# A change to a kernel

A Trainium2 kernel in raw Bass. Each change is traced through the code before it is run; then its result is given, and at the end why.

## The inputs

From the reference program:

~~~python
D_MODEL = 1024
BATCH = 1
SEQ = 512
DEPTH = 2
DEC_BATCH = 8
DEC_SEQ = 8
PAST_LEN = 4096
PAGE_SIZE = 128
H_RET = 4
DK_RET = D_MODEL // 8
DV_RET = D_MODEL // 4
D_RET_QK = H_RET * DK_RET
D_RET_V = H_RET * DV_RET
RET_CHUNK = 128
ROPE_BASE = 10000.0
D_LRU = D_MODEL
N_LRU_BLOCKS = 8
LRU_BLOCK = D_LRU // N_LRU_BLOCKS
CONV_W = 4
RG_C = 8.0
D_FF = 4 * D_MODEL
NORM_EPS = 1e-6
GN_EPS = 1e-5
D_IN = 2 * D_RET_QK + 2 * D_RET_V + 2 * D_LRU + 2 * D_MODEL
kernel_name = 'hybrid_retention_rglru_adaln_step'
_drawn_inputs = setup_inputs
def setup_inputs(seed: int = 0) -> dict:
    key = jax.random.key(seed)
    ks = jax.random.split(key, 32)
    f32 = jnp.float32
    def nrm(k, shape, scale):
        return jax.random.normal(k, shape, f32) * scale
    u = jax.random.uniform(ks[20], (DEPTH, D_LRU), f32, 0.9, 0.999)
    a0 = u ** (1.0 / RG_C)
    lru_lambda = jnp.log(a0) - jnp.log1p(-a0)
    return {
        'x_prompt': nrm(ks[0], (BATCH, SEQ, D_MODEL), 1.0),
        'x_sample': nrm(ks[1], (DEC_BATCH, DEC_SEQ, D_MODEL), 1.0),
        'c_prompt': nrm(ks[2], (BATCH, D_MODEL), 1.0),
        'c_sample': nrm(ks[3], (DEC_BATCH, D_MODEL), 1.0),
        'state_ret': nrm(ks[4], (DEPTH, DEC_BATCH, H_RET, DK_RET, DV_RET), 0.5),
        'state_lru': nrm(ks[5], (DEPTH, DEC_BATCH, D_LRU), 0.5),
        'state_conv': nrm(ks[6], (DEPTH, DEC_BATCH, CONV_W - 1, D_LRU), 1.0),
        'w_ada': nrm(ks[7], (DEPTH, D_MODEL, 6 * D_MODEL), 0.5 * D_MODEL ** -0.5),
        'b_ada': nrm(ks[8], (DEPTH, 6 * D_MODEL), 0.01),
        'norm1_g': 1.0 + nrm(ks[9], (DEPTH, D_MODEL), 0.02),
        'norm2_g': 1.0 + nrm(ks[10], (DEPTH, D_MODEL), 0.02),
        'w_in': nrm(ks[11], (DEPTH, D_MODEL, D_IN), D_MODEL ** -0.5),
        'w_proj_ret': nrm(ks[12], (DEPTH, D_RET_V, D_MODEL), D_RET_V ** -0.5),
        'w_proj_lru': nrm(ks[13], (DEPTH, D_LRU, D_MODEL), D_LRU ** -0.5),
        'w_out': nrm(ks[14], (DEPTH, D_MODEL, D_MODEL), D_MODEL ** -0.5),
        'conv_w': nrm(ks[15], (DEPTH, CONV_W, D_LRU), CONV_W ** -0.5),
        'conv_b': nrm(ks[16], (DEPTH, D_LRU), 0.01),
        'w_rg_a': nrm(ks[17], (DEPTH, N_LRU_BLOCKS, LRU_BLOCK, LRU_BLOCK), LRU_BLOCK ** -0.5),
        'b_rg_a': nrm(ks[18], (DEPTH, D_LRU), 0.01),
        'w_rg_x': nrm(ks[19], (DEPTH, N_LRU_BLOCKS, LRU_BLOCK, LRU_BLOCK), LRU_BLOCK ** -0.5),
        'b_rg_x': nrm(ks[21], (DEPTH, D_LRU), 0.01),
        'lru_lambda': lru_lambda,
        'w_mlp1': nrm(ks[22], (DEPTH, D_MODEL, D_FF), D_MODEL ** -0.5),
        'w_mlp2': nrm(ks[23], (DEPTH, D_FF, D_MODEL), D_FF ** -0.5),
        'final_g': 1.0 + nrm(ks[24], (D_MODEL,), 0.02),
    }
def setup_inputs(seed=0):
    import zlib
    import numpy as np
    out = dict(_drawn_inputs(seed))
    spreads = {}
    factors = {'norm2_g': 4.523, 'b_rg_a': 38.392, 'b_rg_x': 8.0, 'final_g': 8.224}
    for name, (base, spread) in spreads.items():
        noise = np.random.default_rng([zlib.crc32(name.encode()), seed]).standard_normal(out[name].shape)
        drawn = base * np.exp(spread * noise) if base else spread * noise
        out[name] = __import__('jax').numpy.asarray(drawn.astype(out[name].dtype))
    for name, factor in factors.items():
        out[name] = (out[name] * factor).astype(out[name].dtype)
    return out
~~~

## The kernel

This version passes the check below. Parts that the changes do not touch are left out, as marked.

~~~python
from contextlib import ExitStack
import numpy as np
import concourse.bass as bass
from concourse import mybir
F32 = mybir.dt.float32
F32R = mybir.dt.float32r
ALU = mybir.AluOpType
ACT = mybir.ActivationFunctionType
DM, SEQ, DEPTH, DB, DS, PAST = 1024, 512, 2, 8, 8, 4096
HEADS, DK, DV, CHUNK = 4, 128, 256, 128
NORM_EPS, GN_EPS, DEC_W = 1e-6, 1e-5, 4
KT = DM // 128
COLS = 32
HALVES = 64
HALF_P, HALF_S = SEQ // 2, DB * DS // 2
HALF = HALF_P + HALF_S
TOK = 2 * HALF
GROUPS = 1 + DB
ADA_COLS = 6 * DM
ADA_GROUPS = ADA_COLS // 512
# ... lines 21 to 29 stand in the diff
TAPS = STRIP - PAD
AT_Q, AT_K, AT_V = 0, 4, 8
AT_MA, AT_G, AT_XL, AT_GL, AT_RET, AT_MB, AT_LRU, AT_OUT = (16 + 8 * n for n in range(8))
AT_MLP = AT_OUT + 8
QUARTERS = 4
LAYER_TILES = AT_MLP + QUARTERS * 16
STREAM = DEPTH * LAYER_TILES + 4
# ... lines 37 to 46 left out
class Chain:
    def __init__(self, eng, sem, base):
        self.eng, self.sem, self.base, self.n = eng, sem, base, 0
    def link(self, ins, carry=None):
# ... lines 51 to 53 left out
        if carry is not None:
# ... lines 55 to 61 left out
def build(nc, stream, ada_in, x_in, c_in, small_in, fg_in, h0_in, conv_in, wrg_in, state_in, const_in,
          y_out, ret_p_out, lru_out, conv_out, ret_s_out):
    ctx = ExitStack()
    with ctx:
        at = [(nc.sbuf_base + 31) // 32 * 32]
        def place(name, shape, dt=F32, offset=None):
            size = int(np.prod(shape[1:])) * 4
            if offset is None:
                offset = at[0]
                at[0] += (size + 31) // 32 * 32
                assert at[0] <= nc.sbuf_usable_end, (name, at[0])
            t = nc.alloc_sbuf_tensor_at(name, shape, dt, offset=offset)
            offs[name] = offset
            return t
        offs = {}
# ... lines 77 to 80 left out
        h_hi = place("h_hi", [128, KT, TOK], F32R)
# ... lines 82 to 86 left out
        o_t = place("o_t", [128, KT, TOK], F32, offs["b_hi"])
        tmp = place("tmp", [128, 8, TOK])
        side = place("side", [128, 2, 672])
        v_tok = place("v_tok", [128, SEQ // 128, DM], F32, offs["tmp"])
        v_s = place("v_s", [128, DM], F32, offs["side"])
        lo = offs["b_lo"]
        ada_raw = [place(f"ada_raw{n}", [128, 1024], F32, offs["mix"] + n * 4096) for n in range(4)]
        ada_row = place("ada_row", [128, 512], F32, offs["mix"] + 4 * 4096)
        two_raw = [place(f"two_raw{n}", [128, 1024], F32, at_byte) for n, at_byte in
# ... lines 96 to 101 stand in the diff
        p_m = place("p_m", [128, 2, CHUNK], F32, lo + 4096)
        kd_p = place("kd_p", [128, 2, DK], F32, lo + 5120)
        k_st = place("k_st", [128, 2, 2, CHUNK], F32, lo + 6144)
        q_st = place("q_st", [128, 2, 2, CHUNK], F32, lo + 8192)
        s_s = place("s_s", [128, 2, DB, DV], F32, lo)
        k_ss = place("k_ss", [128, NB_S], F32, lo + 16640)
        on_s = place("on_s", [128, DV], F32, lo + 16896)
        wrg = place("wrg", [128, 2, 256])
        taps = place("taps", [128, STRIP])
        kd_s = place("kd_s", [128, DB // 2, DK], F32, offs["taps"])
# ... lines 112 to 114 left out
        small = place("small", [128, DEPTH, NSMALL])
        fg = place("fg", [128, KT])
        lru_c = place("lru_c", [128, DEPTH * KT, GROUPS])
        conv_c = place("conv_c", [128, DEPTH * KT, GROUPS, 3])
        ada = place("ada", [128, 6 * KT, GROUPS])
        ada_sum = place("ada_sum", [128, KT, GROUPS])
        scale1 = place("scale1", [128, KT, GROUPS])
        scale2 = place("scale2", [128, KT, GROUPS])
        c_act = place("c_act", [128, KT, COLS + PAIR])
        sp_pos = place("sp_pos", [128, DEPTH * KT])
        sp_neg = place("sp_neg", [128, DEPTH * KT])
        half_ba = place("half_ba", [128, DEPTH * KT])
        half_bx = place("half_bx", [128, DEPTH * KT])
# ... lines 128 to 145 left out
        misc = ctx.enter_context(nc.psum_tensor("misc", [128, 4, 512], F32))
        def sem(name):
            return ctx.enter_context(nc.semaphore(name))
        raw_loaded = [sem(f"raw_loaded{n}") for n in range(4)]
        h_split, l_split, tile_done, acc_free = sem("h_split"), sem("l_split"), sem("tile_done"), sem("acc_free")
        small_loaded, const_loaded = sem("small_loaded"), sem("const_loaded")
        params_loaded, setup_act, setup_dve = sem("params_loaded"), sem("setup_act"), sem("setup_dve")
        c_loaded = sem("c_loaded")
        x_loaded, tables_loaded, act_squares = sem("x_loaded"), sem("tables_loaded"), sem("act_squares")
# ... lines 155 to 160 stand in the diff
        rstd_ready, xn_ready, h_rounded, h_ready = sem("rstd_ready"), sem("xn_ready"), sem("h_rounded"), sem("h_ready")
        qk_ready, v_turned, v_ready = sem("qk_ready"), sem("v_turned"), sem("v_ready")
        ma_ready = sem("ma_ready")
        stage_ready, scores_ready, masked_ready = sem("stage_ready"), sem("scores_ready"), sem("masked_ready")
        o_ready, s_ready, mv_ready, gstd_ready, norm_chain = sem("o_ready"), sem("s_ready"), sem("mv_ready"), sem("gstd_ready"), sem("norm_chain")
        on_ready, on_turned, o_t_ready, ret_p_stored = sem("on_ready"), sem("on_turned"), sem("o_t_ready"), sem("ret_p_stored")
# ... lines 167 to 180 left out
        gate_chain, x_mixed, x_mlp = sem("gate_chain"), sem("x_mixed"), sem("x_mlp")
# ... lines 182 to 187 left out
        start_at_1 = {
            "dve": (x_mlp, x_mixed, qk_ready, conv_kept, lru_u_ready, scans_done, y_ready, gelu_ready, s_ready),
# ... lines 190 to 205 left out
        def _(sp):
            def load(t, slot):
                sp.dma_start(raw[:, slot, :], stream[bass.ds(t, 1)].rearrange("o p n -> (o p) n")).then_inc(raw_loaded[slot], 16)
            def load_range(lay, first, count):
                with sp.Fori(0, count // 4) as i:
                    for j in range(4):
                        sp.wait_ge(l_split, lay * LAYER_TILES + i * 4 + (first + j + 1))
                        load(lay * LAYER_TILES + i * 4 + (first + j + 4), j)
            def load_ada(n, before):
# ... lines 215 to 231 stand in the diff
            for lay in range(DEPTH):
# ... lines 233 to 259 stand in the diff
                sp.wait_ge(y_done if m < 6 else y_rest, m + 1 if m < 6 else m - 5)
                sp.dma_start(y_out[:, m, :], tmp[:, m, :]).then_inc(stored, 16)
        @block.scalar
        def _(act):
            A = nc.scalar.activation
            for one_more in start_at_1["act"]:
# ... lines 266 to 280 left out
            A(e_neg, tmp[:, 3, 0:16], ACT.Exp, scale=-1.0).then_inc(setup_act, 1)
# ... lines 282 to 295 left out
            def ada_row_out(p):
                act.wait_ge(ada_used, p * 8 + 8)
                A(ada_row[:], misc[:, 2 + p % 2, :], ACT.Copy).then_inc(ada_copied, 1)
            def ada_sum_out(p):
                act.wait_ge(ada_turned, p + 1)
                act.wait_ge(ada_ready, p + 2)
                pair = misc[:, 2 + p % 2, 0:384].rearrange("p (q c) -> p q c", q=4)[:, :, 0:2 * PAIR].rearrange("p q (g c) -> p g q c", g=2)
                A(ada_sum[:].rearrange("p (g q) c -> p g q c", g=2), pair[:, :, :, 0:GROUPS], ACT.Copy).then_inc(ada_out_ready, 1)
# ... lines 304 to 309 left out
            def scale_tile(m, scale):
                A(prompt(one(tmp, m)), prompt(one(x, m)), ACT.Identity, scale=column(scale, m)).then_inc(scaled, 1)
            def load_root_table():
                A(gstd[:, 0:1], eps_n[:], ACT.Sqrt)
            def high(n, shift_at):
                for m in range(KT):
                    act.wait_ge(xn_ready, n * 9 + (m + 2 if n and m else m + 1))
                    A(prompt(one(h_hi, m)), prompt(one(tmp, m)), ACT.Identity, bias=column(ada, m + shift_at)).then_inc(h_rounded, 1)
# ... lines 318 to 330 stand in the diff
                    for m in range(0, KT, 2):
                        A(qk[:, m, :], x[:, m, :], ACT.Square).then_inc(act_squares, 1)
                    ada_row_out(0)
                    load_root_table()
                    ada_sum_out(0)
                    act.wait_ge(scales_ready, 1)
                    for m in range(KT):
                        if m == 4:
                            norm_std(0)
                        scale_tile(m, scale1)
                    ada_row_out(1)
                    ada_sum_out(1)
# ... lines 343 to 351 stand in the diff
                        elif t % 4 == 1:
                            ada_sum_out(p)
                for t in range(AT_V):
                    split_h(lay, AT_Q, 0, t)
                    ada_between(t)
                for j in range(8):
# ... lines 358 to 429 left out
                def lru_gates(m, slot):
# ... lines 431 to 435 left out
                    A(t0, misc[:, 0:2, 0:HALF], ACT.Tanh, bias=col(half_ba), scale=0.5)
                    A(t1, misc[:, 2:4, 0:HALF], ACT.Tanh, bias=col(half_bx), scale=0.5).then_inc(gates_read, 1)
# ... lines 438 to 440 left out
                    A(t2, t0, ACT.Tanh, scale=col(sp_pos))
                    A(t3, t0, ACT.Exp, scale=col(sp_neg)).then_inc(a_ready, 1)
                    act.wait_ge(e_ready, lm + 1)
                    A(t0, t0, ACT.Sqrt, scale=0.25).then_inc(e_root, 1)
                def gelu(t):
                    act.wait_ge(cube_ready, lay * 8 + (t + 1))
                    A(side[:, t % 2, 0:TOK], side[:, t % 2, 0:TOK], ACT.Tanh, scale=0.7978845608028654).then_inc(gelu_tanh, 1)
# ... lines 448 to 472 left out
                act.wait_ge(scales_ready, 2 * lay + 2)
                for m in range(KT):
                    split_h(lay, AT_OUT, 0, m)
                    if m:
                        act.wait_ge(x_mixed, lay * 8 + m + 1)
                        scale_tile(m - 1, scale2)
# ... lines 479 to 490 stand in the diff
                        ada_in_mlp(qt, m)
                        act.wait_ge(u_ready, lay * 32 + qt * 8 + m + 1)
                        A(one(b_hi, m), tmp[:, 2 + m % 2, :].rearrange("p (a b) -> p a b", a=2), ACT.Copy).then_inc(u_rounded, 1)
                    if qt == QUARTERS - 1 and lay == 0:
                        act.wait_ge(scales_ready, 2 * lay + 3)
                    for m in range(8):
                        split_h(lay, AT_MLP + 8, qt * 4, m)
                        ada_in_mlp(qt, 8 + m)
                        if qt == QUARTERS - 1 and m:
                            act.wait_ge(x_mlp, lay * 32 + qt * 8 + m + 1)
                            if lay == 0:
                                scale_tile(m - 1, scale1)
                            else:
                                A(tmp[:, m - 1, :], x[:, m - 1, :], ACT.Identity, scale=fg[:, m - 1:m]).then_inc(scaled, 1)
                            if m == 5:
                                load_root_table()
                act.wait_ge(x_mlp, lay * 32 + 32 + 1)
            square_last(2 * DEPTH)
            A(tmp[:, KT - 1, :], x[:, KT - 1, :], ACT.Identity, scale=fg[:, KT - 1:KT]).then_inc(scaled, 1)
            norm_std(2 * DEPTH)
            act.wait_ge(spread, 2 * DEPTH + 1)
            A(qk[:, 1, :].rearrange("p (a b) -> p a b", a=2), misc[:, 0:2, 0:HALF], ACT.Copy).then_inc(spread_kept, 1)
            act.wait_ge(y_ready, DEPTH * 8 + 1)
            act.wait_ge(conv_kept, DEPTH * 8 + 1)
# ... lines 515 to 520 left out
            for j in range(2):
                act.wait_ge(wrg_loaded[j], 16 * (DEPTH * KT // 2 + 1))
# ... lines 523 to 525 left out
        def _(dve):
# ... lines 527 to 576 left out
            def scale_samples(n, source, scale):
                V.tensor_tensor(by_sample(tmp), by_sample(source), to_samples(scale), ALU.mult).then_inc(s_scaled, 1)
            def shift_samples(shift_at):
                V.tensor_tensor(by_sample(tmp), by_sample(tmp), to_samples(ada[:, shift_at:shift_at + KT, :]), ALU.add).then_inc(xn_ready, 1)
            def low(n, shift_at):
                dve.wait_ge(h_rounded, n * 9 + 2)
                V.tensor_tensor(samples(h_lo), samples(tmp), samples(h_hi).bitcast(F32), ALU.subtract).then_inc(h_ready, 1)
                for m in range(KT):
                    dve.wait_ge(h_rounded, n * 9 + (m + 2 if m else 1))
                    V.scalar_tensor_tensor(prompt(one(h_lo, m)), prompt(one(tmp, m)), column(ada, m + shift_at), prompt(one(h_hi, m)).bitcast(F32),
                                           ALU.add, ALU.subtract).then_inc(h_ready, 1)
            def norm(n, scale, shift_at):
                scale_samples(n, x, scale)
                if n == 0:
                    first_split(1)
                root(n)
                dve.wait_ge(s_scaled, 2 * n + 1)
                dve.wait_ge(spread, n + 1)
                V.tensor_tensor(samples(tmp), samples(tmp), spread_s.unsqueeze(1).to_broadcast([128, KT, 2, HALF_S]), ALU.mult).then_inc(s_scaled, 1)
                for m in range(KT):
                    dve.wait_ge(scaled, n * KT + m + 1)
# ... lines 598 to 605 stand in the diff
                carry(dve)
                def gains(lay, scale, seg, g_at):
                    gb = small[:, bass.ds(lay, 1), g_at:g_at + KT].rearrange("p o k -> p (o k)").unsqueeze(2).to_broadcast([128, KT, GROUPS])
                    V.scalar_tensor_tensor(scale[:], ada[:, seg * KT:(seg + 1) * KT, :], 1.0, gb, ALU.add, ALU.mult).then_inc(scales_ready, 1)
                if lay == 0:
                    first_split(0)
                    dve.wait_ge(ada_ready, 1 + 2)
                    gains(lay, scale1, 1, S_G1)
                    dve.wait_ge(scales_ready, 1)
                    norm(0, scale1, 0)
                    dve.wait_ge(tables_loaded, 16)
                    dve.wait_ge(params_loaded, 16 * 3)
                else:
                    norm(2, scale1, 0)
# ... lines 620 to 667 left out
                with dve.Fori(0, 2) as i:
                    for j in range(4):
# ... lines 670 to 690 left out
                        for half in range(2):
                            pair = 2 * half + j % 2
                            s = s_s[:, e, 2 * pair:2 * pair + 2, :].rearrange("p b n -> p (b n)")
# ... lines 694 to 812 left out
                def gated_add(j, m, gate_at, base, signal, left):
                    dve.wait_ge(signal, left + 1)
                    a = acc[j % 2][:, :, 0:HALF]
                    gate = ada[:, bass.ds(m + gate_at, 1), 0:1].rearrange("p o q -> p (o q)")
                    gs = ada[:, bass.ds(m + gate_at, 1), 1:GROUPS].rearrange("p o (a b) -> p (o a) b", a=2).unsqueeze(3).to_broadcast([128, 2, 4, DS])
                    V.scalar_tensor_tensor(prompt(one(x, m)), prompt(a), gate, prompt(one(x, m)), ALU.mult, ALU.add)
                    ts = x_part[:, j % 2, :]
                    V.tensor_tensor(ts.rearrange("p (a b t) -> p a b t", a=2, t=DS), sample(a).rearrange("p a (b t) -> p a b t", t=DS), gs, ALU.mult).then_inc(acc_free, 1)
# ... lines 821 to 827 stand in the diff
                        done(lay, AT_OUT, i, j)
                        gated_add(j, i * 4 + j, 2 * KT, lambda: copied(lay, AT_OUT, i, j), x_mixed, lay * 8 + i * 4 + max(j - 1, 0))
                        split_l(lay, AT_OUT, i, j)
                dve.wait_ge(x_mixed, lay * 8 + KT + 1)
                dve.wait_ge(scales_ready, lay * 2 + 2)
                norm(2 * lay + 1, scale2, 3 * KT)
                for qt in range(QUARTERS):
                    with dve.Fori(0, 2) as i:
                        for j in range(4):
                            n, m = lay * 32 + qt * 8 + i * 4 + j, i * 4 + j
                            done(lay, AT_MLP, qt * 4 + i, j)
                            V.tensor_scalar(tmp[:, j % 2, :].rearrange("p (a b) -> p a b", a=2), acc[j % 2][:, :, 0:HALF], 0.0, None, ALU.max).then_inc(acc_free, 1)
                            split_l(lay, AT_MLP, qt * 4 + i, j)
# ... lines 841 to 852 stand in the diff
            root(2 * DEPTH)
            dve.wait_ge(spread_kept, 1)
            halves = lambda row: row.rearrange("p (a b) -> p a b", a=2)
            for m in range(6):
                dve.wait_ge(scaled, 2 * DEPTH * KT + m + 1)
                V.tensor_tensor(halves(tmp[:, m, :]), halves(tmp[:, m, :]), misc[:, 0:2, 0:HALF], ALU.mult).then_inc(y_done, 1)
        @block.gpsimd
        def _(pool):
            G = nc.gpsimd
            def sum_squares(wait, chain, between=None):
                for m in range(KT - 1):
                    if m == 5 and between is not None:
                        between()
                    wait(m)
                    if m == 0:
                        G.tensor_tensor(qk[:, 0, :], x[:, m, :], x[:, m, :], ALU.mult).then_inc(square_chain, 1)
                        continue
                    G.tensor_tensor(qk[:, 1, :], x[:, m, :], x[:, m, :], ALU.mult).then_inc(square_chain, 1)
                    pool.wait_ge(square_chain, chain + m * 2)
# ... lines 872 to 878 stand in the diff
            pool.sem_inc(ada_ready, 2)
            for one_more in start_at_1["pool"]:
                pool.sem_inc(one_more, 1)
# ... lines 882 to 894 stand in the diff
                        pool.wait_ge(qk_ready, lay * 8 + 8 + 1)
                        pool.wait_ge(o_ready, lay * 8 + i * 4 + max(c - 1, 0) + 1)
                        cols = slice((c // 2) * HALF + (c % 2) * CHUNK, (c // 2) * HALF + (c % 2) * CHUNK + CHUNK)
                        for e in range(2):
                            h = i * 2 + e
                            G.tensor_copy(k_st[:, c % 2, e, :], qk[:, bass.ds(h + 4, 1), cols].rearrange("p o t -> p (o t)"))
# ... lines 901 to 928 left out
                        G.tensor_tensor(arg, g, g, ALU.mult).then_inc(cube_chain, 1)
                        pool.wait_ge(cube_chain, n * 2 + 1)
                        carry(pool)
                        G.tensor_scalar(arg, arg, 0.044715, 1.0, ALU.mult, ALU.add).then_inc(cube_chain, 1)
                        pool.wait_ge(cube_chain, n * 2 + 2)
                        G.tensor_tensor(arg, arg, g, ALU.mult).then_inc(cube_ready, 1)
# ... lines 935 to 954 stand in the diff
                G.tensor_tensor(tmp[:, m, :], tmp[:, m, :], qk[:, 1, :], ALU.mult).then_inc(y_rest, 1)
        @block.tensor
        def _(pe):
            M = nc.tensor.matmul
            for one_more in start_at_1["pe"]:
                pe.sem_inc(one_more, 1)
            def stream_tile(lay, off, i, j, rhs_hi, rhs_lo, ready=None):
                pe.wait_ge(l_split, lay * LAYER_TILES + i * 4 + (off + j + 1))
                pe.wait_ge(acc_free, lay * LAYER_TILES + i * 4 + (off + j + 1))
                for k in range(KT):
                    if ready is not None:
# ... lines 966 to 988 left out
            def spread_root(n):
                pe.wait_ge(rstd_ready, n + 1)
                for h in range(2):
                    rows, _ = strips_of(h)
                    last = M(misc[:, h, 0:HALF], pick[rows, :], rstd[rows, :], start=True, stop=True)
                last.then_inc(spread, 1)
# ... lines 995 to 1002 left out
            def first_pair(lay, off, n):
                pe.wait_ge(l_split, lay * LAYER_TILES + off + 2)
                pe.wait_ge(acc_free, lay * LAYER_TILES + off + 2)
                for j in range(2):
                    for k in range(KT):
                        if j == 0:
                            pe.wait_ge(h_rounded, n * 9 + k + 2)
                        for w in (weight_h, weight_l):
                            for half in range(2):
                                M(acc[j][:, half, 0:HALF], w[:, j, k * 128:(k + 1) * 128], h_hi[:, k, half * HALF:(half + 1) * HALF], start=(k == 0 and w is weight_h), stop=False)
                for j in range(2):
                    for k in range(KT):
                        if j == 0:
                            pe.wait_ge(h_ready, n * 9 + k + 2)
                        for half in range(2):
                            last = M(acc[j][:, half, 0:HALF], weight_h[:, j, k * 128:(k + 1) * 128], h_lo[:, k, half * HALF:(half + 1) * HALF], start=False, stop=(k == KT - 1))
# ... lines 1019 to 1025 stand in the diff
                    for j in range(4):
                        pe.wait_ge(loaded[j], loads * 16 + 16)
                        for kk in range(2):
                            k = 2 * j + kk
                            cols = slice(COLS * (k % 4), COLS * (k % 4 + 1))
# ... lines 1031 to 1048 stand in the diff
                    turn(0)
                    first_mean()
                    ada_group(2, 0, first_raw[2], first_loaded[2])
                    spread_root(0)
# ... lines 1053 to 1064 stand in the diff
                for t in range(2, AT_V):
                    stream_tile(lay, AT_Q, 0, t, h_hi, h_lo)
                    ada_between(t)
                def turn_v(n, j):
                    pe.wait_ge(acc_free, n[0] + (j + 3))
                    pe.wait_ge(v_ready, n[1] + j + 1)
                    src = o_t[:, 2 + j % 2, :]
# ... lines 1072 to 1075 left out
                for j in range(8):
                    stream_tile(lay, AT_V, 0, j, h_hi, h_lo)
# ... lines 1078 to 1090 left out
                for i in range(2):
                    for c in range(4):
# ... lines 1093 to 1099 left out
                        stream_tile(lay, AT_MA, lay * 0, 4 * i + c, h_hi, h_lo)
# ... lines 1101 to 1133 left out
                for i in range(2):
                    for j in range(4):
# ... lines 1136 to 1140 left out
                        stream_tile(lay, AT_G, i, j, h_hi, h_lo)
# ... lines 1142 to 1155 left out
                plain(lay, AT_XL, h_hi, h_lo)
                def gates(m, slot, turn):
                    n = lay * 8 + m
                    if turn == 1:
                        pe.wait_ge(conv_kept, n + 1 + 1)
                    pe.wait_ge(wrg_loaded[slot], lay * 64 + i * 16 + 16 * turn)
# ... lines 1162 to 1169 left out
                with pe.Fori(0, 2) as i:
                    for j in range(4):
                        if j % 2 == 0:
                            gates(i * 2 + j // 2, j // 2, 1)
                        stream_tile(lay, AT_GL, i, j, h_hi, h_lo)
                with pe.Fori(0, 2) as i:
                    for j in range(4):
                        if j % 2 == 0:
                            gates(i * 2 + (4 + j // 2), j // 2, 3)
                        stream_tile(lay, AT_RET, i, j, b_hi, b_lo, b_parts(o_split, lay * 8 + 1) if j == 0 else None)
# ... lines 1180 to 1191 stand in the diff
                    for m in range(0 if qt else 2, 8):
                        stream_tile(lay, AT_MLP, qt * 4, m, h_hi, h_lo)
                        ada_in_mlp(qt, m)
                    for m in range(8):
                        stream_tile(lay, AT_MLP + 8, qt * 4, m, b_hi, b_lo, b_parts(u_split, lay * 32 + qt * 8) if m in (0, 4) else None)
                        ada_in_mlp(qt, 8 + m)
            mean_square(2 * DEPTH)
            spread_root(2 * DEPTH)
def constants():
    t = np.zeros((128, NCONST), np.float32)
    def put(name, value):
        a, b = _off[name]
        value = np.asarray(value, np.float32)
        t[:value.shape[0], a:b] = value.reshape(value.shape[0], -1)
    half = DK // 2
    inv = np.float32(10000.0) ** (-np.arange(half, dtype=np.float32) / np.float32(half))
    pos_p = np.arange(SEQ, dtype=np.float32).reshape(2, HALF_P)
    pos_s = np.tile(np.float32(PAST) + np.arange(DS, dtype=np.float32), DB).reshape(2, HALF_S)
    pos = np.concatenate([pos_p, pos_s], axis=1)
    ang = (pos[None] * inv[:, None, None]).astype(np.float32).astype(np.float64)
    put("cos", np.concatenate([np.cos(ang)] * 2))
    put("sin", np.concatenate([np.sin(ang), -np.sin(ang)]))
    log_g = np.log1p(-np.exp2(-5.0 - np.arange(HEADS)))
    idx, ids = np.arange(CHUNK), np.arange(DS)
    q = np.concatenate([np.exp((idx + 1.0)[None] * log_g[:, None]), np.exp((ids + 1.0)[None] * log_g[:, None])], axis=1)
# ... lines 1217 to 1234 left out
def tiles(w):
    return w.reshape(KT, 128, -1, 128).transpose(2, 1, 0, 3).reshape(-1, 128, 1024)
def ada_tiles(w):
    return w.reshape(4, 2, 128, ADA_GROUPS, 512).transpose(3, 0, 2, 1, 4).reshape(-1, 128, 1024)
def per_feature(a):
    a = np.moveaxis(a, -1, 0)
    return np.ascontiguousarray(np.moveaxis(a.reshape((KT, 128) + a.shape[1:]), 0, 1))
def behind_prompt(a):
    return np.ascontiguousarray(np.concatenate([np.zeros_like(a[:, :, :1]), a], axis=2))
def kernel(**inputs):
# ... lines 1245 to 1248 left out
    for l in range(DEPTH):
        z = a["w_in"][l]
        cut = lambda lo, hi: tiles(z[:, lo:hi])
        w += [cut(0, 2048), cut(5120, 6144), cut(2048, 3072), cut(3072, 4096), cut(4096, 5120),
              tiles(a["w_proj_ret"][l]), cut(6144, 7168), tiles(a["w_proj_lru"][l]), tiles(a["w_out"][l])]
        w1, w2 = tiles(a["w_mlp1"][l]), a["w_mlp2"][l]
# ... lines 1255 to 1261 stand in the diff
    small = np.concatenate([
        a["b_ada"].reshape(DEPTH, 48, 128), a["norm1_g"].reshape(DEPTH, KT, 128), a["norm2_g"].reshape(DEPTH, KT, 128),
        a["conv_w"].reshape(DEPTH, DEC_W * KT, 128)] + [a[n].reshape(DEPTH, KT, 128) for n in ("conv_b", "b_rg_a", "b_rg_x", "lru_lambda")], axis=1)
    w_rg = np.concatenate([a["w_rg_a"], a["w_rg_x"]], axis=3).reshape(DEPTH * KT, 128, 256)
    arrays = {
        "stream": stream,
        "ada_in": w_ada,
        "x_in": np.ascontiguousarray(np.concatenate([xp, xs], axis=3).reshape(128, KT, TOK)),
        "c_in": np.ascontiguousarray(per_feature(np.concatenate([a["c_prompt"], a["c_sample"]])).reshape(128, KT * GROUPS)),
        "small_in": np.ascontiguousarray(small.transpose(2, 0, 1)),
        "fg_in": np.ascontiguousarray(a["final_g"].reshape(KT, 128).T),
        "h0_in": behind_prompt(a["state_lru"].reshape(DEPTH, DB, KT, 128).transpose(3, 0, 2, 1).reshape(128, DEPTH * KT, DB)),
        "conv_in": behind_prompt(a["state_conv"].reshape(DEPTH, DB, 3, KT, 128).transpose(4, 0, 3, 1, 2).reshape(128, DEPTH * KT, DB, 3)),
        "wrg_in": np.concatenate([w_rg, w_rg[:2]]),
# ... lines 1276 to 1278 left out
    outs = {
        "y_out": (128, KT, TOK), "ret_p_out": (DEPTH * HEADS, DK, DV), "lru_out": (128, DEPTH * KT, GROUPS),
        "conv_out": (128, DEPTH * KT, GROUPS, 3), "ret_s_out": (DEPTH, DB, HEADS, DK, DV),
# ... lines 1282 to 1287 left out
    y = np.asarray(r["y_out"]).reshape(128, KT, 2, HALF)
    rows = lambda t: t.transpose(2, 3, 1, 0).reshape(-1, DM)
    lru = np.asarray(r["lru_out"]).reshape(128, DEPTH, KT, GROUPS).transpose(1, 3, 2, 0).reshape(DEPTH, GROUPS, DM)
    conv = np.asarray(r["conv_out"]).reshape(128, DEPTH, KT, GROUPS, 3).transpose(1, 3, 4, 2, 0).reshape(DEPTH, GROUPS, 3, DM)
    return (rows(y[..., :HALF_P]).reshape(1, SEQ, DM), rows(y[..., HALF_P:]).reshape(DB, DS, DM),
            np.asarray(r["ret_p_out"]).reshape(DEPTH, 1, HEADS, DK, DV), lru[:, :1], conv[:, :1],
            np.asarray(r["ret_s_out"]), lru[:, 1:], conv[:, 1:])
~~~

## The check

Each version is built for the chip and then run in the instruction-level simulator with its race detector on. The run must end, and the outputs must be finite and agree with the reference within bounds. A version can fail by a data race, a semaphore race, a deadlock, NaN or inf, wrong values, a read of memory that it has not written, or a refusal by the build. The simulator fills memory that was never written with NaN and refuses most reads of bytes that still belong to an earlier tile.

## Change 1, to the kernel above

~~~diff
--- before.py
+++ after.py
@@ -21,9 +21,10 @@
 ADA_PROLOGUE = 4
 ADA_PAIRS = ADA_GROUPS // 2
 PAIR = 16
-ADA_JOINT = ADA_GROUPS - 2
-ADA_SHIFT = 1 - ADA_PROLOGUE
-ADA_NEXT = 8
+ADA_ORDER = ((0, 1), (0, 0), (0, 2), (0, 4), (0, 3), (0, 5), (1, 1), (1, 0), (1, 2), (1, 4), (1, 3), (1, 5))
+ADA_JOINT = {1: 8, 2: 16, 3: 20}
+ADA_MLP = 12
+NORM_SHIFT = [ADA_ORDER.index(pair) + 1 for pair in ((0, 0), (0, 3), (1, 0), (1, 3))]
 NB_S = DB * DS
 PAD = DEC_W - 1
 STRIP = PAD + SEQ + DB * (PAD + DS)
@@ -96,6 +97,7 @@
                    enumerate([offs["qk"] + 2 * TOK * 4 + q * 4096 for q in range(3)] + [offs["side"]])]
         first_raw = [ada_raw] + [[place(f"first_raw{g}_{q}", [128, 1024], F32, offs[home] + q * 4096) for q in range(4)]
                                  for g, home in ((1, "b_hi"), (2, "b_lo"), (3, "h_lo"))]
+        third_raw = [place(f"third_raw{q}", [128, 1024], F32, offs["h_hi"] + q * 4096) for q in range(4)]
         x_part = place("x_part", [128, 2, NB_S], F32, offs["side"] + 4096)
         s_p = place("s_p", [128, 2, DV], F32, lo)
         on_p = place("on_p", [128, 2, DV], F32, lo + 2048)
@@ -155,6 +157,7 @@
         ada_loaded = [sem(f"ada_loaded{n}") for n in range(4)]
         first_loaded = [ada_loaded] + [[sem(f"first_loaded{g}_{n}") for n in range(4)] for g in range(1, ADA_PROLOGUE)]
         two_loaded = [sem(f"two_loaded{n}") for n in range(4)]
+        third_loaded = [sem(f"third_loaded{n}") for n in range(4)]
         ada_used, ada_copied = sem("ada_used"), sem("ada_copied")
         ada_turned, ada_out_ready, ada_ready, scales_ready = sem("ada_turned"), sem("ada_out_ready"), sem("ada_ready"), sem("scales_ready")
         squares_ready, square_chain, mean_ready, std_ready = sem("squares_ready"), sem("square_chain"), sem("mean_ready"), sem("std_ready")
@@ -215,17 +218,14 @@
                 for j in range(4):
                     sp.wait_ge(ada_used, before * 4 + j + 1)
                     sp.dma_start(ada_raw[j][:], ada_in[n * 4 + j]).then_inc(ada_loaded[j], 16)
-            def load_first(n):
+            def load_into(n, slots, loaded):
                 for j in range(4):
-                    sp.dma_start(first_raw[n][j][:], ada_in[(n + 2) % ADA_PROLOGUE * 4 + j]).then_inc(first_loaded[n][j], 16)
-            def load_two(n):
-                for j in range(4):
-                    sp.dma_start(two_raw[j][:], ada_in[n * 4 + j]).then_inc(two_loaded[j], 16)
+                    sp.dma_start(slots[j][:], ada_in[n * 4 + j]).then_inc(loaded[j], 16)
             def load_step(lay, t):
                 sp.wait_ge(l_split, lay * LAYER_TILES + (t + 1))
                 load(lay * LAYER_TILES + (t + 4), t % 4)
             for n in range(ADA_PROLOGUE):
-                load_first(n)
+                load_into(n, first_raw[n], first_loaded[n])
             for t in (2, 3):
                 load(t, t)
             sp.dma_start(const[:, NFIRST:NCONST], const_in[:, NFIRST:NCONST]).then_inc(tables_loaded, 16)
@@ -233,27 +233,32 @@
                 if lay == 0:
                     for t in range(AT_MA):
                         load_step(lay, t)
-                        if t % 2 == 1 and t < 13:
+                        if t % 2 == 1 and t < 9:
                             n = ADA_PROLOGUE + t // 2
                             load_ada(n, n - 1)
                 else:
                     load_range(lay, 0, AT_MA)
                 load_range(lay, AT_MA, AT_OUT + 4 - AT_MA)
-                n = lay * ADA_GROUPS + ADA_JOINT
+                n = ADA_JOINT[2 * lay + 1]
                 sp.wait_ge(m_split, lay * KT + KT)
-                load_ada(n, n - 1 - lay)
-                load_two(n + 1)
+                load_ada(n, n - 1 - 3 * lay)
+                load_into(n + 1, two_raw, two_loaded)
+                load_into(n + 2, third_raw, third_loaded)
+                load_into(n + 3, first_raw[3], first_loaded[3])
                 load_range(lay, AT_OUT + 4, 4)
                 if lay == 0:
                     for qt in range(QUARTERS):
                         for t in range(16):
                             sp.wait_ge(l_split, qt * 16 + (AT_MLP + t + 1))
                             load(qt * 16 + (AT_MLP + t + 4), t % 4)
-                            if t % 8 == 0:
-                                load_ada(qt * 2 + (ADA_GROUPS + t // 8), qt * 2 + (ADA_GROUPS + t // 8 - 1))
-                    n = ADA_GROUPS + ADA_NEXT
-                    load_ada(n, n - 1)
-                    load_two(n + 1)
+                            if t == 0:
+                                n = ADA_MLP + qt
+                                load_ada(n, n - 1 if qt else ADA_JOINT[1])
+                            if qt == QUARTERS - 1 and t == 10:
+                                load_into(ADA_JOINT[2] + 2, third_raw, third_loaded)
+                                load_into(ADA_JOINT[2] + 3, first_raw[3], first_loaded[3])
+                                load_into(ADA_JOINT[2] + 1, two_raw, two_loaded)
+                                load_ada(ADA_JOINT[2], ADA_JOINT[2] - 1)
                 else:
                     load_range(lay, AT_MLP, LAYER_TILES - AT_MLP)
             for m in range(0, KT, 2):
@@ -318,13 +323,17 @@
                     if m == 0:
                         act.wait_ge(xn_ready, n * 9 + (2 if n else 9))
                         A(samples(h_hi), samples(tmp), ACT.Copy).then_inc(h_rounded, 1)
-            def joint(n, pair, scale, shift_at):
+            def joint(n, scale, shift_at):
+                group = ADA_JOINT[n]
                 square_last(n)
                 scale_tile(KT - 1, scale)
                 norm_std(n)
-                ada_row_out(pair)
-                ada_sum_out(pair)
+                ada_row_out(group // 2)
+                ada_sum_out(group // 2)
+                act.wait_ge(ada_ready, NORM_SHIFT[n] + 2)
+                act.wait_ge(ada_used, (group + 3) * 4)
                 high(n, shift_at)
+                ada_row_out(group // 2 + 1)
             for lay in range(DEPTH):
                 if lay == 0:
                     act.wait_ge(x_loaded, 16)
@@ -343,9 +352,11 @@
                     act.wait_ge(ada_ready, 2 + 2)
                     high(0, 0)
                 else:
-                    joint(2, ADA_PAIRS + ADA_NEXT // 2, scale1, 0)
+                    joint(2, scale1, 0)
                 def ada_between(t):
-                    if lay == 0 and 2 <= t < 14:
+                    if lay == 1 and t == 2:
+                        ada_sum_out(ADA_JOINT[2] // 2 + 1)
+                    if lay == 0 and 2 <= t < 10:
                         p = (ADA_PROLOGUE + (t - 2) // 2) // 2
                         if t % 4 == 0:
                             ada_row_out(p)
@@ -479,12 +490,14 @@
                     if m == 5:
                         load_root_table()
                 act.wait_ge(x_mixed, lay * 8 + KT + 1)
-                joint(2 * lay + 1, lay * ADA_PAIRS + ADA_JOINT // 2, scale2, 3 * KT)
+                joint(2 * lay + 1, scale2, 3 * KT)
                 def ada_in_mlp(qt, t):
-                    if lay == 0 and t == 11:
-                        ada_row_out(ADA_PAIRS + qt)
-                    if lay == 0 and t == 12:
-                        ada_sum_out(ADA_PAIRS + qt)
+                    if qt == 0 and t == 2:
+                        ada_sum_out(ADA_JOINT[2 * lay + 1] // 2 + 1)
+                    if lay == 0 and qt % 2 and t == 3:
+                        ada_row_out((ADA_MLP + qt) // 2)
+                    if lay == 0 and qt % 2 and t == 4:
+                        ada_sum_out((ADA_MLP + qt) // 2)
                 for qt in range(QUARTERS):
                     for m in range(8):
                         split_h(lay, AT_MLP, qt * 4, m)
@@ -598,8 +611,9 @@
                     V.tensor_tensor(prompt(one(tmp, m)), prompt(one(tmp, m)), spread_p, ALU.mult).then_inc(xn_ready, 1)
                     if m == (0 if n else KT - 1):
                         dve.wait_ge(s_scaled, 2 * n + 2)
-                        dve.wait_ge(ada_ready, (2 if n == 0 else lay * ADA_PAIRS + 4) + 2)
+                        dve.wait_ge(ada_ready, NORM_SHIFT[n] + 2)
                         shift_samples(shift_at)
+                dve.wait_ge(ada_used, (ADA_JOINT[n] if n else 0) * 4 + 16)
                 low(n, shift_at)
             for lay in range(DEPTH):
                 dve.wait_ge(x_mlp, lay * 32 + 1)
@@ -821,7 +835,7 @@
                     base()
                     xs = sample(one(x, m))
                     V.tensor_tensor(xs, xs, ts.rearrange("p (a b) -> p a b", a=2), ALU.add).then_inc(signal, 1)
-                dve.wait_ge(ada_ready, lay * ADA_PAIRS + ADA_JOINT // 2 + 2)
+                dve.wait_ge(ada_ready, ADA_ORDER.index((lay, 4)) + 1 + 2)
                 gains(lay, scale2, 4, S_G2)
                 with dve.Fori(0, 2) as i:
                     for j in range(4):
@@ -841,12 +855,12 @@
                             dve.wait_ge(u_rounded, n + 1)
                             V.tensor_tensor(one(b_lo, m), tmp[:, 2 + j % 2, :].rearrange("p (a b) -> p a b", a=2), one(b_hi, m).bitcast(F32), ALU.subtract).then_inc(u_split, 1)
                     if qt == QUARTERS - 1 and lay == 0:
-                        dve.wait_ge(ada_ready, ADA_PAIRS + ADA_PROLOGUE // 2 + 2)
+                        dve.wait_ge(ada_ready, ADA_ORDER.index((1, 1)) + 1 + 2)
                         gains(lay + 1, scale1, 1, S_G1)
                     with dve.Fori(0, 2) as i:
                         for j in range(4):
                             done(lay, AT_MLP + 8, qt * 4 + i, j)
-                            dve.wait_ge(ada_ready, lay * ADA_PAIRS + ADA_PAIRS + 2)
+                            dve.wait_ge(ada_ready, ADA_ORDER.index((lay, 5)) + 1 + 2)
                             gated_add(j, i * 4 + j, 5 * KT, lambda: copied(lay, AT_MLP + 8, qt * 4 + i, j), x_mlp,
                                       lay * 32 + qt * 8 + i * 4 + max(j - 1, 0))
                             split_l(lay, AT_MLP + 8, qt * 4 + i, j)
@@ -872,7 +886,8 @@
                     G.tensor_tensor(qk[:, 0, :], qk[:, 0, :], qk[:, 1, :], ALU.add).then_inc(square_chain, 1)
                     pool.wait_ge(square_chain, chain + m * 2 + 1)
                 pool.sem_inc(squares_ready, 1)
-            def add_bias(p, at_layer, seg):
+            def add_bias(p):
+                at_layer, seg = ADA_ORDER[p]
                 pool.wait_ge(ada_out_ready, p + 1)
                 bias = small[:, bass.ds(at_layer, 1), seg * KT:(seg + 1) * KT].rearrange("p o q -> p (o q)").unsqueeze(2).to_broadcast([128, KT, GROUPS])
                 G.tensor_tensor(ada[:, seg * KT:(seg + 1) * KT, :], ada_sum[:], bias, ALU.add).then_inc(ada_ready, 1)
@@ -882,13 +897,12 @@
             pool.wait_ge(small_loaded, 16)
             for lay in range(DEPTH):
                 if lay == 0:
-                    add_bias(0, lay, 1)
-                    add_bias(1, lay, 0)
-                    for seg in range(ADA_PROLOGUE // 2, ADA_JOINT // 2):
-                        add_bias(seg, lay, seg)
+                    for p in range(4):
+                        add_bias(p)
                     pool.wait_ge(tables_loaded, 16)
                 else:
-                    add_bias(lay * ADA_PAIRS + ADA_NEXT // 2, lay, ADA_NEXT // 2)
+                    add_bias(ADA_JOINT[2] // 2)
+                    add_bias(ADA_JOINT[2] // 2 + 1)
                 with pool.Fori(0, 2) as i:
                     for c in range(4):
                         n = lay * 8 + i * 4 + c
@@ -935,20 +949,18 @@
                 pool.wait_ge(acc_free, lay * LAYER_TILES + (AT_LRU + 2))
                 carry(pool)
                 sum_squares(lambda m: pool.wait_ge(x_mixed, lay * 8 + m + 1 + 1), 2 * lay * 13)
-                add_bias(lay * ADA_PAIRS + ADA_JOINT // 2, lay, ADA_JOINT // 2)
+                add_bias(ADA_JOINT[2 * lay + 1] // 2)
+                add_bias(ADA_JOINT[2 * lay + 1] // 2 + 1)
                 for qt in range(QUARTERS):
-                    def add_in_mlp():
-                        if lay == 0:
-                            add_bias(ADA_PAIRS + qt, lay + 1, qt)
                     for j in range(8):
                         pool.wait_ge(acc_free, lay * LAYER_TILES + qt * 16 + (AT_MLP + j + 3))
                         G.tensor_tensor(tmp[:, 2 + j % 2, :], tmp[:, j % 2, :], tmp[:, j % 2, :], ALU.mult).then_inc(u_ready, 1)
+                        if lay == 0 and qt % 2 and j == 6:
+                            add_bias((ADA_MLP + qt) // 2)
                     if qt == QUARTERS - 1:
                         pool.wait_ge(mean_ready, lay * 2 + 2)
                         carry(pool)
-                        sum_squares(lambda m: pool.wait_ge(x_mlp, lay * 32 + qt * 8 + m + 1 + 1), (2 * lay + 1) * 13, add_in_mlp)
-                    else:
-                        add_in_mlp()
+                        sum_squares(lambda m: pool.wait_ge(x_mlp, lay * 32 + qt * 8 + m + 1 + 1), (2 * lay + 1) * 13)
             pool.wait_ge(spread_kept, 1)
             pool.wait_ge(scaled, (2 * DEPTH + 1) * KT)
             for m in range(6, KT):
@@ -1019,7 +1031,7 @@
                     last.then_inc(tile_done, 1)
             pe.wait_ge(setup_dve, 1)
             for lay in range(DEPTH):
-                def ada_group(n, loads, slots=ada_raw, loaded=ada_loaded):
+                def ada_group(n, loads, slots=ada_raw, loaded=ada_loaded, between=None):
                     p, odd = n // 2, n % 2
                     pe.wait_ge(ada_ready, p + 1)
                     at_col = 0 if odd else PAIR
@@ -1031,18 +1043,24 @@
                             last = M(misc[cols, 2 + p % 2, :], c_act[:, k, at_col:at_col + COLS], slots[j][:, kk * 512:(kk + 1) * 512],
                                      start=(odd == 0 and k < 4), stop=(odd == 1 and k >= 4))
                         last.then_inc(ada_used, 1)
+                        if j == 1 and between is not None:
+                            between()
                 def turn(p):
                     pe.wait_ge(ada_copied, p + 1)
                     pe.wait_ge(const_loaded, 16)
                     for q in range(4):
                         last = M(misc[:, 2 + p % 2, q * 96:(q + 1) * 96], ada_row[:, q * 128:(q + 1) * 128], strips, start=True, stop=True)
                     last.then_inc(ada_turned, 1)
-                def joint(n, loads, two, which):
-                    ada_group(n, loads)
+                def joint(which):
+                    n, before = ADA_JOINT[which], {1: 5, 2: 10, 3: 11}[which]
+                    def spread_and_turn():
+                        spread_root(which)
+                        turn(n // 2)
+                    ada_group(n, before)
                     mean_square(which)
-                    ada_group(n + 1, two, two_raw, two_loaded)
-                    spread_root(which)
-                    turn(n // 2)
+                    ada_group(n + 1, which - 1, two_raw, two_loaded)
+                    ada_group(n + 2, which - 1, third_raw, third_loaded, spread_and_turn)
+                    ada_group(n + 3, which, first_raw[3], first_loaded[3])
                 if lay == 0:
                     ada_group(0, 0, first_raw[0], first_loaded[0])
                     ada_group(1, 0, first_raw[1], first_loaded[1])
@@ -1053,12 +1071,14 @@
                     ada_group(3, 0, first_raw[3], first_loaded[3])
                     turn(1)
                 else:
-                    joint(ADA_GROUPS + ADA_NEXT, ADA_SHIFT + ADA_GROUPS - 1 + ADA_NEXT, 1, 2)
+                    joint(2)
                 def ada_between(t):
-                    if lay == 0 and 2 <= t < 14:
+                    if lay == 1 and t == 2:
+                        turn(ADA_JOINT[2] // 2 + 1)
+                    if lay == 0 and 2 <= t < 10:
                         n = ADA_PROLOGUE + (t - 2) // 2
                         if t % 2 == 0:
-                            ada_group(n, n + ADA_SHIFT)
+                            ada_group(n, n - ADA_PROLOGUE + 1)
                         elif t % 4 == 1:
                             turn(n // 2)
                 first_pair(lay, AT_Q, 2 * lay)
@@ -1180,12 +1200,14 @@
                 plain(lay, AT_MB, h_hi, h_lo)
                 plain(lay, AT_LRU, b_hi, b_lo, b_parts(acc_free, lay * LAYER_TILES + (AT_MB + 2)))
                 plain(lay, AT_OUT, b_hi, b_lo, b_parts(m_split, lay * 8))
-                joint(lay * ADA_GROUPS + ADA_JOINT, ADA_SHIFT + lay * (ADA_GROUPS - 2) + ADA_JOINT, 2 * lay, 2 * lay + 1)
+                joint(2 * lay + 1)
                 def ada_in_mlp(qt, t):
-                    if lay == 0 and t % 8 == 3:
-                        ada_group(ADA_GROUPS + qt * 2 + t // 8, ADA_SHIFT + qt * 2 + (ADA_GROUPS - 1 + t // 8))
-                    if lay == 0 and t == 12:
-                        turn(ADA_PAIRS + qt)
+                    if qt == 0 and t == 2:
+                        turn(ADA_JOINT[2 * lay + 1] // 2 + 1)
+                    if lay == 0 and t == 3:
+                        ada_group(ADA_MLP + qt, qt + 6)
+                    if lay == 0 and qt % 2 and t == 4:
+                        turn((ADA_MLP + qt) // 2)
                 for qt in range(QUARTERS):
                     if qt == 0:
                         first_pair(lay, AT_MLP, 2 * lay + 1)
@@ -1255,7 +1277,8 @@
         for q in range(QUARTERS):
             w += [w1[q * 8:(q + 1) * 8], tiles(w2[q * 1024:(q + 1) * 1024])]
     w.append(w[0][:STREAM - DEPTH * LAYER_TILES])
-    w_ada = np.concatenate([ada_tiles(a["w_ada"][l]) for l in range(DEPTH)])
+    w_ada = [ada_tiles(a["w_ada"][l]).reshape(ADA_PAIRS, -1, 128, 1024) for l in range(DEPTH)]
+    w_ada = np.concatenate([w_ada[l][seg] for l, seg in ADA_ORDER])
     stream = np.concatenate(w)
     xp = per_feature(a["x_prompt"][0]).reshape(128, KT, 2, HALF_P)
     xs = per_feature(a["x_sample"].reshape(NB_S, DM)).reshape(128, KT, 2, HALF_S)
~~~

### Trace

1. The diff in order.
- Constants: `ADA_ORDER`, `ADA_JOINT = {1: 8, 2: 16, 3: 20}`, `ADA_MLP = 12`, `NORM_SHIFT`.
- SBUF: `third_raw` is laid over `h_hi`, with four `third_loaded` semaphores.
- SP: `load_into` replaces two helpers. Joint loads grow to four groups (`ada_raw`, `two_raw`, `third_raw`, `first_raw[3]`), and MLP loads shrink to one group per quarter.
- ScalarE: `joint` gains waits on `ada_ready` and `ada_used`, plus a second `ada_row_out` after `high`. `ada_sum_out` of the second pair moves to t == 2.
- VectorE: `ada_ready` thresholds are renumbered, and an `ada_used` wait goes before `low`.
- GpSimd: `add_bias(p)` is called twice after the norm sums, then at j == 6 of odd quarters in layer 0.
- TensorE: `joint` runs four groups, with `spread_root` and `turn` inside the third. The second `turn` is at t == 2.
- Host: `w_ada` is reordered.

2. Pair numbering. The host concatenates pair p's two groups in `ADA_ORDER`. The prologue uses groups 0 to 3 (p0, p1) and `ada_between` uses 4 to 7 (p2, p3). Joint 1 takes 8 to 11 (p4 = (0,3), p5 = (0,5)), and the MLP takes 12 to 15. Joint 2 takes 16 to 19 and joint 3 takes 20 to 23. `NORM_SHIFT` is [2, 5, 8, 11]. `ada_ready` begins at 2, so `NORM_SHIFT[n] + 2` is reached exactly when that shift's bias is added. The numbering agrees.

3. Do the load counts of `ada_raw` agree? Its users are group 0, then 4 to 7 with loads 1 to 4, then 8 with `before` 5. Groups 12 to 15 follow with `qt + 6` = 6 to 9, then 16 with 10 and 20 with 11. Each waits `loads * 16 + 16`. On the SP side, `load_ada(12, 8)` waits for `ada_used` 33 + j, which is group 8's read of slot j. `load_ada(20, 16)` waits for 65 + j. Both name the slot's last reader.

4. Is `third_raw` overwritten or loaded too early? It takes 4 × 4096 = 16384 bytes, and `h_hi` has 8 × 576 × 4 = 18432. At joint 1, SP first waits for `m_split` at 8. The PE's `AT_MB` reads of `h_hi` precede its `AT_LRU` and `AT_OUT` tiles, and the Trainium skill's TensorE page says matmuls complete in program order. ScalarE writes `h_hi` only after `act.wait_ge(ada_used, (group + 3) * 4)`, which is 44 for group 8, so group 10 is used. VectorE writes `h_lo` after `ada_used` 48, so group 11 is used. These writes are ordered. Lines that may alias these buffers further are left out.

5. PSUM in joint 1. Groups 8 and 9 go to bank 2 of `misc`, and groups 10 and 11 to bank 3. `spread_root` writes banks 0 and 1, and `turn(4)` writes bank 2 after `ada_copied` 5. ScalarE reads bank 2 while the PE fills bank 3, and the skill's PSUM page counts a collision by bank and quadrant. `ada_group` for p5 asks for `ada_ready` 6, meaning p0 to p3 are done, so bank 3's earlier sum has been read. Inside group 10, `between` runs after k = 0 to 3 and opens no region in bank 3. Nothing is lost there.

6. Can joint 1 itself stall? ScalarE's `ada_row_out(4)` needs `ada_used` 40, given by group 9. `turn(4)` follows, `ada_sum_out(4)` raises `ada_out_ready` to 5, and GpSimd's `add_bias(4)` raises `ada_ready` to 7. `high` can then run, and `ada_row_out(5)` waits for 48 from group 11. None of these waits on GpSimd beyond p4, so the joint finishes.

7. GpSimd after p4. The next lines are `add_bias(ADA_JOINT[2 * lay + 1] // 2 + 1)`, which is `add_bias(5)` in layer 0, and only then `for qt in range(QUARTERS): ... for j in range(8)`. `add_bias(5)` begins with `pool.wait_ge(ada_out_ready, p + 1)`, a wait for 6. Who gives the sixth increment? Increments come from `ada_sum_out` alone in the printed lines: p0 and p1 in the prologue, p2 and p3 in `ada_between`, p4 in the joint. That makes five. The sixth is `if qt == 0 and t == 2: ada_sum_out(ADA_JOINT[2 * lay + 1] // 2 + 1)`.

8. Does ScalarE reach t == 2 without GpSimd? Its loop runs `split_h(lay, AT_MLP, qt * 4, m)`, `ada_in_mlp(qt, m)`, `act.wait_ge(u_ready, lay * 32 + qt * 8 + m + 1)`, then the copy into `b_hi`.
- m = 0: `ada_in_mlp(0, 0)` does nothing, then the wait is for `u_ready` 1.
- m = 1: the wait is for `u_ready` 2.
- m = 2: only here would `ada_sum_out(5)` be issued.
`u_ready` is raised by GpSimd's `G.tensor_tensor(tmp[:, 2 + j % 2, :], ...).then_inc(u_ready, 1)`, at j = 0 and j = 1. That instruction stands behind `add_bias(5)` in the same in-order program.

9. Might `u_ready` or `ada_out_ready` start above zero? The pool and act lists of `start_at_1` are left out. A read of tile m guarded by m + 1 fits a base of 0. Even a base of 1 passes only m = 0, because the wait for 2 at m = 1 still needs GpSimd's j = 0. A base of 1 for `ada_out_ready` would let `add_bias(0)` read `ada_sum` before any write, against the passing code. The cycle holds: GpSimd waits for ScalarE's m = 2, and ScalarE waits for GpSimd's j = 0.

10. Other engines. The PE issues `turn(5)` after its tile m = 2, but that only raises `ada_turned`, which ScalarE has not reached. No other engine raises `u_ready` in the printed lines. Layer 1's start differs: `add_bias(9)` waits for `ada_sum_out` at `ada_between(2)`, and the printed ScalarE steps before it ask nothing of the GpSimd loop that follows. The odd-quarter `add_bias` at j == 6 comes after ScalarE's t = 4 step, which needs only j up to 3, so it closes as well.

11. Weighing. Loads, aliases and banks hold in the printed lines. The wait placed ahead of GpSimd's squaring loop closes a cycle on every schedule, in layer 0 and before any output of the MLP. The forecast is a hang in which ScalarE waits on `u_ready` and GpSimd on `ada_out_ready`.

Verdict before the run: it deadlocks (chance of passing: 4 in 100).

### Result

The version deadlocked.

~~~text
DeadlockException: Deadlock detected!
simulate(): machine quiescent with 18 timeline(s) still parked — deadlock:
  core 0 I-12821: parked on SemWait { wait: SyncWait { sync_type: semaphore, id: 105, ant_name: Some("l_split"), wait_mode: sem_ge_imm, wait_value: Some(84), wait_reg: None }, receive_overhead_ns: 12 }
  core 0 I-1436: parked on SemWait { wait: SyncWait { sync_type: semaphore, id: 218, ant_name: Some("u_ready"), wait_mode: sem_ge_imm, wait_value: Some(1), wait_reg: None }, receive_overhead_ns: 8 }
  core 0 I-22960: parked on SemWait { wait: SyncWait { sync_type: semaphore, id: 219, ant_name: Some("u_rounded"), wait_mode: sem_ge_reg, wait_value: None, wait_reg: Some("DVE_tmp_4392") }, receive_overhead_ns: 11 }
  core 0 I-308: parked on SemWait { wait: SyncWait { sync_type: semaphore, id: 105, ant_name: Some("l_split"), wait_mode: sem_ge_imm, wait_value: Some(84), wait_reg: None }, receive_overhead_ns: 0 }
  core 0 I-8491: parked on SemWait { wait: SyncWait { sync_type: semaphore, id: 144, ant_name: Some("ada_out_ready"), wait_mode: sem_ge_imm, wait_value: Some(6), wait_reg: None }, receive_overhead_ns: 35 }
[cut]
~~~

## Trying a fix

Steps 7 and 8 found it: GpSimd's `ada_out_ready` 6 belongs to `add_bias(5)`, ScalarE's `u_ready` 1 to m = 0. Layer 1 repeats the slip with `add_bias(11)`. A repair must put the second bias inside the squaring loop, past j = 1.

~~~diff
--- before.py
+++ after.py
@@ -951,9 +951,10 @@
                 sum_squares(lambda m: pool.wait_ge(x_mixed, lay * 8 + m + 1 + 1), 2 * lay * 13)
                 add_bias(ADA_JOINT[2 * lay + 1] // 2)
-                add_bias(ADA_JOINT[2 * lay + 1] // 2 + 1)
                 for qt in range(QUARTERS):
                     for j in range(8):
                         pool.wait_ge(acc_free, lay * LAYER_TILES + qt * 16 + (AT_MLP + j + 3))
                         G.tensor_tensor(tmp[:, 2 + j % 2, :], tmp[:, j % 2, :], tmp[:, j % 2, :], ALU.mult).then_inc(u_ready, 1)
+                        if qt == 0 and j == 6:
+                            add_bias(ADA_JOINT[2 * lay + 1] // 2 + 1)
                         if lay == 0 and qt % 2 and j == 6:
                             add_bias((ADA_MLP + qt) // 2)
~~~

ScalarE needs only j = 0 and 1 to reach t == 2, so j == 6 closes both layers' cycles. The sum is added before VectorE waits for `ada_ready` 8 or 14, and group 12 asks only for 7. Pair order and counts stay the same. The risk is a race the hang hid, in the wider aliases or in the joint loads late in quarter 3, where many lines are left out. Chance of passing: 77 in 100.

The patched version passed the check.

The run confirms that both cycles are gone and that the race detector finds nothing in the wider aliases or late loads; the patched version was not run on a chip. The patch cures the fault and keeps the four-group joint whole. It gives up only an earlier place for the second bias, now behind seven squarings. No run tested the layer 1 cycle or its repair alone. The try's "must" is too strong: the bias could also stay in front of the loop if the turn and the `ada_sum_out` of the second pair were moved ahead of ScalarE's first wait for `u_ready` (not run).

## Why change 1 failed

The deciding rule is that a wait in an in-order program must not stand ahead of the increments that another engine needs before it can satisfy that wait. It comes from the code's own waits. Before the change, each joint had one pair, whose `ada_sum_out` ScalarE issued inside the joint, and `add_in_mlp` came after a quarter's squarings. The Trainium skill's page on debugging hangs names unsatisfiable semaphore waits as a cause, so a chip would hang too (not run).

The trace in hindsight. The forecast was right. Steps 7 and 8 decided it. Step 9 rested on left-out `start_at_1` lists. The message settles the doubt about `u_ready`: ScalarE's wait at m = 0 never passed. For `ada_out_ready`, the five increments and GpSimd's parked wait fit the base of 0. Step 4's left-out aliases brought no report in the run of the patched version, which covers both layers. The trace follows the cycle in layer 0 only; the same printed order would close it at joint 3 in layer 1 (not run), and the patched line covers both layers.

To carry over. When a change moves a producer's step into another engine's later loop, list what that engine must wait for before reaching it, and check that the consumer's wait does not stand in front of the increments that satisfy those waits.
